# A change to a kernel

A Trainium2 kernel in raw Bass. Each change is traced through the code before it is run; then its result is given, and at the end why.

## The inputs

From the reference program:

~~~python
D_MODEL = 1024
BATCH = 1
SEQ = 2048
DEPTH = 1
DEC_BATCH = 1
DEC_SEQ = 64
PAST_LEN = 1024
CHUNK = 64
A_HEADS = 6
A_HEAD_DIM = 64
A_WIDTH = A_HEADS * A_HEAD_DIM
A_PAST_CHUNKS = 8
A_PAST_ROWS = A_PAST_CHUNKS * CHUNK
A_BAND = A_PAST_ROWS + CHUNK
A_REL_MIN = -(CHUNK - 1)
A_REL_MAX = 128
A_REL_SIZE = A_REL_MAX - A_REL_MIN + 1
ATT_SCALE = A_HEAD_DIM ** -0.5
B_HEADS = 6
B_HEAD_DIM = 64
B_WIDTH = B_HEADS * B_HEAD_DIM
B_GROUPS = 2
B_HPG = B_HEADS // B_GROUPS
B_STATE = 128
B_CONV = 4
B_CONV_DIM = B_WIDTH + 2 * B_GROUPS * B_STATE
SSD_CHUNK = 128
C_GROUPS = 4
C_GROUP_DIM = 64
C_WIDTH = C_GROUPS * C_GROUP_DIM
C_CHUNK = 128
D_MIX = A_WIDTH + B_WIDTH + C_WIDTH
IN_SIZES = (A_WIDTH, A_WIDTH, A_WIDTH, B_WIDTH, B_CONV_DIM, B_HEADS, C_WIDTH, C_WIDTH)
N_IN = 3 * A_WIDTH + B_WIDTH + B_CONV_DIM + B_HEADS + 2 * C_WIDTH
D_FF = 2816
FFN_CONV = 3
DN_ALPHA = (2 * DEPTH) ** 0.25
DN_BETA = (8 * DEPTH) ** -0.25
LN_EPS = 1e-5
RMS_EPS = 1e-5
~~~

The reference program's inputs, by name, type and shape:

~~~text
x_prompt: float32 [1, 2048, 1024]
x_sample: float32 [1, 64, 1024]
cache_attn_k: float32 [1, 1, 512, 6, 64]
cache_attn_v: float32 [1, 1, 512, 6, 64]
state_ssm: float32 [1, 1, 6, 64, 128]
state_ssm_conv: float32 [1, 1, 3, 896]
state_ffn_conv: float32 [1, 1, 2, 5632]
ln_in_g: float32 [1024]
ln_in_b: float32 [1024]
w_in: float32 [1, 1024, 2950]
attn_rel_bias: float32 [1, 6, 192]
ssm_conv_w: float32 [1, 4, 896]
ssm_conv_b: float32 [1, 896]
ssm_dt_bias: float32 [1, 6]
ssm_a_log: float32 [1, 6]
ssm_d: float32 [1, 6]
gmlp_w: float32 [1, 4, 128, 128]
gmlp_b: float32 [1, 4, 128]
mix_norm_g: float32 [1, 1024]
w_out: float32 [1, 1024, 1024]
ln1_g: float32 [1, 1024]
ln1_b: float32 [1, 1024]
ffn_w_in: float32 [1, 1024, 5632]
ffn_conv_w: float32 [1, 3, 5632]
ffn_conv_b: float32 [1, 5632]
ffn_w_out: float32 [1, 2816, 1024]
ln2_g: float32 [1, 1024]
ln2_b: float32 [1, 1024]
~~~

## The kernel

This version passes the check below. Parts that the changes do not touch are left out, as marked.

~~~python
from contextlib import ExitStack
import concourse.bass as bass
from concourse import mybir
F32 = mybir.dt.float32
F32R = mybir.dt.float32r
ALU = mybir.AluOpType
ACT = mybir.ActivationFunctionType
P = 128
D = 1024
KD = D // P
SEQ = 2048
NSMP = 64
# ... lines 13 to 24 left out
KF = DFF // P
# ... lines 26 to 33 left out
def wait_if(eng, sem, value):
    if not isinstance(value, int) or value > 0:
        eng.wait_ge(sem, value)
def alone(eng):
    eng.nop(nofuse=True)
# ... lines 39 to 44 left out
class Place:
    def __init__(self, nc, ctx, stage):
        self.nc, self.ctx, self.stage = nc, ctx, stage
    def sb(self, name, shape, dt=F32):
        return self.ctx.enter_context(self.nc.sbuf_tensor(f"{self.stage}_{name}", shape, dt))
    def here(self):
        return -(-self.nc.sbuf_base // 32) * 32
    def over(self, name, at, shape, dt=F32):
        return self.nc.alloc_sbuf_tensor_at(f"{self.stage}_{name}", shape, dt, offset=at)
    def ps(self, name, shape):
        return self.ctx.enter_context(self.nc.psum_tensor(f"{self.stage}_{name}", shape, F32))
    def sem(self, name):
        return self.nc.alloc_semaphore(f"{self.stage}_{name}")
# ... lines 58 to 68 left out
def project_rows(nc, d):
    with nc.cleanup_on_exit(), ExitStack() as ctx:
# ... lines 71 to 73 left out
        NW = 1024 + HEADS + CW
        w_raw = m.sb("w_raw", [P, KD, NW])
        w_hi, w_lo = m.sb("w_hi", [P, KD, NW], F32R), m.sb("w_lo", [P, KD, NW], F32R)
# ... lines 77 to 87 left out
        w_loaded = [m.sem(f"w_loaded{k}") for k in range(KD)]
        w_hi_done, w_lo_done = m.sem("w_hi_done"), m.sem("w_lo_done")
# ... lines 90 to 99 left out
        def half(t):
# ... lines 101 to 109 left out
        with nc.Block() as block:
# ... lines 111 to 150 left out
                def step(t, p, i):
                    if not isinstance(t, int) or t + 2 <= NT:
                        pool.wait_ge(xg_done, t + 1)
                        alone(pool)
                        load_x(t + 2, p)
# ... lines 156 to 243 left out
                def step(t, p, i):
                    n = n_rows(t)
                    if not isinstance(t, int) or t + 1 <= NT:
                        lo(t + 1, 1 - p)
                    if not isinstance(t, int) or t + 2 <= NT:
                        norm(t + 2, p, i + 1)
                    dve.wait_ge(y_done, t + 1)
                    dve.wait_ge(act_out_done, t + 1)
                    if not (isinstance(t, int) and t < 2):
                        dve.wait_ge(y_stored[p], 64 * i)
                    dve.tensor_copy(v_out[:n, p, :], ps_y[:n, p, 0, 0:AW])
                    dve.tensor_copy(dt_out[:n, p, :HEADS], ps_y[:n, p, 2, 0:HEADS]).then_inc(vdt_done, 1)
                tiles(dve, step)
            @block.tensor
            def _(pe):
                pe.wait_ge(ident_done, 1)
                def turn(t, p):
# ... lines 261 to 293 left out
def project_features(nc, d):
    with nc.cleanup_on_exit(), ExitStack() as ctx:
# ... lines 296 to 301 left out
        W = 2 * AW + XBC
        w_raw = m.sb("w_raw", [P, 4, W])
        w_hi, w_lo = m.sb("w_hi", [P, KD, W], F32R), m.sb("w_lo", [P, KD, W], F32R)
# ... lines 305 to 313 left out
        w_loaded = [m.sem(f"w_loaded{k}") for k in range(4)]
        w_hi_done, w_lo_done = m.sem("w_hi_done"), m.sem("w_lo_done")
# ... lines 316 to 346 left out
        with nc.Block() as block:
            @block.sync
            def _(sp):
                for k in range(KD):
                    if k in (1, 3):
                        ks = half_features(k // 2)
# ... lines 353 to 359 left out
                def step(g, p, i):
                    n = width(g)
                    for j in range(NQK):
                        sp.wait_ge(qk_lo_done, NQK * g + j + 1)
                        alone(sp)
                        rows = slice(j * P, (j + 1) * P)
                        sp.dma_start(d["qk_hi"][rows, gcols(g)], qk_hi[:, j % 2, :n].bitcast(F32)).then_inc(qk_stored[j % 2], 16)
                        sp.dma_start(d["qk_lo"][rows, gcols(g)], qk_lo[:, j % 2, :n].bitcast(F32)).then_inc(qk_stored[j % 2], 16)
                    for j in range(NXBC):
                        sp.wait_ge(silu_done, NXBC * g + j + 1)
                        alone(sp)
                        sp.dma_start(d["xbc_t"][:, j, gcols(g)], conv_out[:, j % 2, :n]).then_inc(xbc_stored[j % 2], 16)
# ... lines 372 to 405 left out
                def step(g, p, i):
                    if not isinstance(g, int) or g + 2 <= NG:
                        pool.wait_ge(xt_lo_done, g + 2)
                        alone(pool)
                        load_xt(g + 2, p)
# ... lines 411 to 417 left out
            def _(act):
                for k in range(KD):
                    act.wait_ge(w_loaded[k % 4], 32 * (k // 4 + 1))
                    act.copy(w_hi[:, k, :], w_raw[:, k % 4, :]).then_inc(w_hi_done, 1)
                    if k in (0, 3):
                        ks = half_features(k // 3)
                        act.wait_ge(first_xt_loaded[k // 3], 16)
                        act.copy(xt_hi[:, 0, ks, :], xt[:, 0, ks, :]).then_inc(xt_hi_done, 1)
                def split_hi(g, p, i):
                    n = width(g)
                    act.wait_ge(xt_loaded[p], 16 * (i + p))
                    wait_if(act, y_done, NM * (g - 1))
                    act.copy(xt_hi[:, p, :, :n], xt[:, p, :, :n]).then_inc(xt_hi_done, 1)
# ... lines 431 to 462 left out
            def _(dve):
                for k in range(KD):
# ... lines 465 to 467 left out
                    if k in (0, 3):
                        ks = half_features(k // 3)
# ... lines 470 to 472 left out
                def split_lo(g, p):
                    n = width(g)
                    dve.wait_ge(xt_hi_done, g + 2)
                    dve.tensor_tensor(xt_lo[:, p, :, :n], xt[:, p, :, :n], xt_hi[:, p, :, :n].bitcast(F32),
                                      ALU.subtract).then_inc(xt_lo_done, 1)
# ... lines 478 to 566 left out
def attention(nc, d):
    with nc.cleanup_on_exit(), ExitStack() as ctx:
# ... lines 569 to 589 left out
        s_done, biased, ntop_done, exp_done = m.sem("s_done"), m.sem("biased"), m.sem("ntop_done"), m.sem("exp_done")
# ... lines 591 to 597 left out
        def tiles(eng, step, before_last=None):
# ... lines 599 to 610 left out
        def heads(eng, step, before_last=None):
            def tile_step(before, cur, after, p):
                for h in range(HEADS):
                    prev = (cur, p, h - 1) if h else (before, 1 - p, HEADS - 1) if before else None
                    nxt, nxt2 = [(cur, p, x) if x < HEADS else (after, 1 - p, x - HEADS) if after else None
# ... lines 616 to 618 left out
        def tile_count(b, p, each, ahead=0):
            return each * (b.t // 2 + ahead) if isinstance(b.t, int) else each // 2 * (b.t - p) + each * ahead
        with nc.Block() as block:
# ... lines 622 to 639 left out
                def step(before, cur, after, p):
                    if after is not None:
                        wait_if(sp, s_done, HEADS * cur.t)
                        alone(sp) if not isinstance(cur.t, int) else None
                        load(after, 1 - p)
# ... lines 645 to 673 left out
                def step(before, cur, after, p):
                    if before is not None:
                        store_o(before, 1 - p)
# ... lines 677 to 728 left out
                def step(prev, cur, nxt, nxt2):
                    if nxt2:
                        add_bias(nxt2)
                    take_rest(cur)
                    if prev:
                        normalise(prev)
# ... lines 735 to 767 left out
                def step(prev, cur, nxt, nxt2):
                    if nxt:
                        exp(nxt)
                    take_pt(cur)
# ... lines 772 to 777 left out
            def _(pe):
# ... lines 779 to 803 left out
                def turn(x):
# ... lines 805 to 835 left out
                def step(prev, cur, nxt, nxt2):
                    if nxt2:
                        score(nxt2)
                    turn(cur)
                    if prev:
                        out(prev)
# ... lines 842 to 864 left out
def ssd_and_gmlp(nc, d):
    with nc.cleanup_on_exit(), ExitStack() as ctx:
# ... lines 867 to 915 left out
        with nc.Block() as block:
# ... lines 917 to 933 left out
                def step(t, b, p, i):
                    n = n_rows(t)
                    sp.wait_ge(oc_done, t + 1)
                    alone(sp)
                    sp.dma_start(d["mixed"][tile_rows(t), 2 * AW:], oc[:n, p, :]).then_inc(o_stored[p], 16)
                    sp.wait_ge(ob_done, t + 1)
                    alone(sp)
                    sp.dma_start(d["mixed"][tile_rows(t), AW:2 * AW], ob[:n, p, :]).then_inc(o_stored[p], 16)
                    if not isinstance(t, int) or t + 4 <= NT:
                        load(t + 4, b)
# ... lines 944 to 978 left out
                def step(t, b, p, i):
                    if not isinstance(t, int) or t + 1 <= NT:
                        scale(t + 1, 1 - p)
                    back(t, b, p, i)
# ... lines 983 to 1009 left out
                def step(t, b, p, i):
                    if not isinstance(t, int) or t + 1 <= NT:
                        front(t + 1, 1 - p)
# ... lines 1013 to 1017 left out
            def _(dve):
# ... lines 1019 to 1061 left out
                def differences(t, p):
# ... lines 1063 to 1192 left out
def mix_out(nc, d):
    with nc.cleanup_on_exit(), ExitStack() as ctx:
        m = Place(nc, ctx, "mo")
        segs = [(0, AW), (AW, AW), (2 * AW, CW)]
        w_raw = m.sb("w_raw", [P, KD, D])
        w_hi, w_lo = m.sb("w_hi", [P, KD, D], F32R), m.sb("w_lo", [P, KD, D], F32R)
# ... lines 1199 to 1207 left out
        w_loaded = [m.sem(f"w_loaded{k}") for k in range(KD)]
        w_hi_done, w_lo_done, vec_loaded, g_mix_loaded = m.sem("w_hi_done"), m.sem("w_lo_done"), m.sem("vec_loaded"), m.sem("g_mix_loaded")
# ... lines 1210 to 1212 left out
        m_turned, m_hi_done, m_lo_done, mm_done = m.sem("m_turned"), m.sem("m_hi_done"), m.sem("m_lo_done"), m.sem("mm_done")
# ... lines 1214 to 1231 left out
        with nc.Block() as block:
# ... lines 1233 to 1252 left out
                def step(t, p, i):
                    if exists(t, 2):
                        load_mx(t + 2, p)
                    if exists(t, 2):
                        load_x(t + 2, p)
# ... lines 1258 to 1275 left out
                def step(t, p, i):
                    n = n_rows(t)
                    if not (isinstance(t, int) and t == NT):
                        pool.wait_ge(y_done, t + 1)
                        alone(pool)
                        pool.dma_start(d["x1_rows"][tile_rows(t), :], y[:n, p, :]).then_inc(y_stored[p], 16)
                    if not (isinstance(t, int) and t == 0):
                        store_yt(t - 1, 1 - p)
# ... lines 1284 to 1319 left out
                def step(t, p, i):
                    n = n_rows(t)
                    if exists(t, 1):
                        hi_m(t + 1, 1 - p)
                    if exists(t, 2):
                        squares(t + 2, p, i + 1)
                    act.wait_ge(var_done, t + 1)
                    act.activation(sd[:n, 1:2], sd[:n, 0:1], ACT.Sqrt).then_inc(sd_done, 1)
                    if not (isinstance(t, int) and t == 0):
                        take_yt(t - 1, 1 - p, i - 1 + p)
# ... lines 1330 to 1332 left out
            def _(dve):
# ... lines 1334 to 1363 left out
                def step(t, p, i):
# ... lines 1365 to 1384 left out
                    dve.tensor_scalar(sd[:n, 0:1], mv[:n, 1:2], EPS, None, ALU.add).then_inc(var_done, 1)
# ... lines 1386 to 1390 left out
                    dve.scalar_tensor_tensor(out=y[:n, p, :], in0=y[:n, p, :], scalar=mv[:n, 0:1], in1=g_ln[:n, :],
                                             op0=ALU.subtract, op1=ALU.mult).then_inc(gain_done, 1)
                    dve.wait_ge(gain_done, t + 1)
                    dve.scalar_tensor_tensor(out=y[:n, p, :], in0=y[:n, p, :], scalar=rs[:n, :], in1=b_ln[:n, :],
                                             op0=ALU.mult, op1=ALU.add).then_inc(y_done, 1)
                tiles(dve, step)
            @block.tensor
            def _(pe):
# ... lines 1399 to 1414 left out
                def step(t, p, i):
# ... lines 1416 to 1425 left out
                    if first:
                        for k in range(KD):
                            if k == 6:
                                turn_m(1, 1)
                            pe.wait_ge(w_lo_done, k + 1)
# ... lines 1431 to 1436 left out
                    last.then_inc(mm_done, 1)
# ... lines 1438 to 1441 left out
def ffn_up(nc, d):
    with nc.cleanup_on_exit(), ExitStack() as ctx:
        m = Place(nc, ctx, "fu")
        H = 2
        NQ = 3
        PW = 704
        KH = KD // 2
        WX = 356
        MT = 2 * KF
        NU = NQ * KF
        LASTP = SEQ - 2 * PW - 354
        GAP = H + LASTP
        SMP = GAP + H
        ORDER = (1, 2, 6, 5, 7, 3, 4)
# ... lines 1456 to 1468 stand in the diff
        vecs, states = m.sb("vecs", [P, 6, MT]), m.sb("states", [P, 4, MT])
# ... lines 1470 to 1476 left out
        xb_zeroed, rest_loaded = m.sem("xb_zeroed"), m.sem("rest_loaded")
# ... lines 1478 to 1483 stand in the diff
                                                              m.sem("gate_done"), m.sem("h_done"))
# ... lines 1485 to 1487 left out
        def width(q):
            return 354 if q == NQ - 1 else 352
        def units(eng, body):
            for q in range(NQ):
# ... lines 1492 to 1498 left out
        def is_first(q, j):
            return q == 0 and isinstance(j, int) and j == 0
        def before(q, j):
            return (q - 1, KF - 1) if isinstance(j, int) and j == 0 else (q, j - 1)
        def ahead(q, j, n):
            if isinstance(j, int) and j + n >= KF:
                return (q + 1, j + n - KF) if q + 1 < NQ else None
# ... lines 1506 to 1511 stand in the diff
            return (a[:, :, m_:m_ + 1] if isinstance(m_, int) else a[:, :, bass.ds(m_, 1)]).rearrange("p a b -> p (a b)")
        with nc.Block() as block:
            @block.sync
            def _(sp):
                def load_raw(q, j, p):
                    for half in range(2):
                        at = j * P + half * DFF
                        cols = slice(at, at + P) if isinstance(at, int) else bass.ds(at, P)
                        sp.dma_start(w_raw[:, p, half], d["ffn_w_in"][:, cols].rearrange("(k p) c -> p k c", p=P)).then_inc(raw_loaded[p], 16)
                def x_block(slot, ks, g, q, done):
                    r = PW * q + 352 * g + (2 if g and q == NQ - 1 else 0)
                    if g and q == NQ - 1:
                        sp.dma_start(xb[:, slot, :, 0:GAP], d["x1t"][:, ks, r - H:SEQ]).then_inc(done, 16)
                        sp.dma_start(xb[:, slot, :, SMP:SMP + NSMP], d["x1t"][:, ks, SEQ:ROWS]).then_inc(done, 16)
                    elif r == 0:
                        sp.dma_start(xb[:, slot, :, H:H + 352], d["x1t"][:, ks, 0:352]).then_inc(done, 16)
                    else:
                        sp.dma_start(xb[:, slot, :, 0:H + width(q)], d["x1t"][:, ks, r - H:r + width(q)]).then_inc(done, 16)
                def load_x(q):
                    lo_k, hi_k = slice(0, KH), slice(KH, KD)
# ... lines 1532 to 1542 left out
                load_raw(0, 1, 1)
                def store_h(q, j):
                    u = KF * q + j
                    k = slice(j, j + 1) if isinstance(j, int) else bass.ds(j, 1)
# ... lines 1547 to 1549 left out
                    alone(sp)
                    if q < NQ - 1:
                        sp.dma_start(d["h_t"][:, k, r0 + n:r0 + 2 * n].rearrange("p a c -> p (a c)"), val1[:, :n]).then_inc(h_stored[1], 16)
                    else:
                        sp.dma_start(d["h_t"][:, k, r0 + n:SEQ].rearrange("p a c -> p (a c)"), val1[:, :LASTP]).then_inc(h_stored[1], 16)
                        sp.dma_start(d["h_t"][:, k, SEQ:ROWS].rearrange("p a c -> p (a c)"), val1[:, GAP:GAP + NSMP]).then_inc(h_stored[1], 16)
# ... lines 1556 to 1576 stand in the diff
                sp.dma_start(d["prompt_ffn_conv"].rearrange("c (m p) -> (c m) p", p=P), states_t[:, 0, :]).then_inc(states_stored, 16)
                sp.dma_start(d["sample_ffn_conv"].rearrange("c (m p) -> (c m) p", p=P), states_t[:, 1, :]).then_inc(states_stored, 16)
                sp.wait_ge(states_stored, 32)
            def loaded_x(q):
                return 16 * (q + 1), (32 * (q + 1) if q < NQ - 1 else 32 * q + 64)
            def differences(eng, q):
                n = H + width(q)
                b11, b21, b12, b22 = (xb[:, s, :, :n] for s in (X_B11, X_B21, X_T1, X_B22))
                t1, t2, t3, t4 = (xb[:, s, :, :n] for s in (X_T1, X_T2, X_T3, X_T4))
                def t3_step():
# ... lines 1587 to 1589 left out
                    eng.wait_ge(xb_zeroed, 2 if q == NQ - 1 else 1)
                    if q:
                        eng.wait_ge(x_lo_done, 7 * q)
                    eng.tensor_tensor(t3, b22, b12, ALU.subtract).then_inc(t_done, 1)
                def t1_step():
                    eng.wait_ge(t_done, 4 * q + 1)
                    eng.tensor_tensor(t1, b12, b11, ALU.subtract).then_inc(t_done, 1)
                def t2_step():
                    eng.wait_ge(t_done, 4 * q + 2)
                    eng.tensor_tensor(t2, b22, t1, ALU.subtract).then_inc(t_done, 1)
                def t4_step():
                    eng.wait_ge(t_done, 4 * q + 3)
                    eng.tensor_tensor(t4, b21, t2, ALU.subtract).then_inc(t_done, 1)
                return t3_step, t1_step, t2_step, t4_step
            @block.gpsimd
# ... lines 1605 to 1624 stand in the diff
                    pool.wait_ge(conv_done, 4 * u + 3)
                    pool.wait_ge(gate_done, 2 * u + 2)
# ... lines 1627 to 1662 stand in the diff
                        act.copy(w_hi[:, p, W_A22], w_raw[:, p, 1, KH:]).then_inc(w_hi_done, 1)
                def split_x_hi(q, slot):
                    n = H + width(q)
                    if slot < 2:
                        act.wait_ge(xb_loaded[slot], 16 * (q + 1))
                        act.wait_ge(xb_zeroed, 1)
                    else:
                        act.wait_ge(t_done, 4 * q + {X_T2: 3, X_T1: 2, X_T3: 1, X_B22: 1, X_T4: 4}[slot])
                    if q:
                        act.wait_ge(mm_done, 7 * (KF * q - 1) + slot + 1)
                    act.copy(x_hi[:, slot, :, :n], xb[:, slot, :, :n]).then_inc(x_hi_done, 1)
                def tap0(q, j, which, out, src):
                    n = width(q)
                    mt = j + KF * (which in (1, 3))
                    alone(act)
                    act.activation(out, src[:, 0:n], ACT.Identity, bias=one(vecs[:, 3, :], mt), scale=one(vecs[:, 0, :], mt)).then_inc(tap0_done, 1)
                def tap0_c21(q, j):
                    u = KF * q + j
                    act.wait_ge(mm_done, 7 * u + 7)
# ... lines 1682 to 1686 left out
                def silu_c12(q, j):
                    u = KF * q + j
# ... lines 1689 to 1704 stand in the diff
                act.wait_ge(vec_done, 1)
                def body(q, j, p):
# ... lines 1707 to 1709 left out
                    nxt = ahead(q, j, 1)
                    turn = isinstance(j, int) and j == KF - 1 and q + 1 < NQ
                    if not is_first(q, j):
                        parity_of[0] = 1 - p
                        tap0_c21(*before(q, j))
                    act.wait_ge(mm_done, 7 * u + 1)
                    act.copy(p1[:, :w], ps_a[:, p, :w]).then_inc(copy_done, 1)
                    if not is_first(q, j):
# ... lines 1718 to 1725 stand in the diff
                        split_x_hi(q + 1, 1)
                    act.wait_ge(add_done, 3 * u + 1)
                    wait_if(act, h_done, 2 * (u - 2) + 2)
# ... lines 1729 to 1742 stand in the diff
                    wait_if(act, h_stored[1], stored1(u, q))
                    if q == NQ - 1:
# ... lines 1745 to 1752 stand in the diff
                    if q == NQ - 1:
                        act.wait_ge(gap_done, 2 * (u - KF * q) + 2)
                        keep_states(c12, j)
                    tap0(q, j, 0, gate1[:, :n], c12)
                    if turn:
                        split_x_hi(q + 1, 5)
                        split_x_hi(q + 1, 6)
                def keep_states(src, mt):
                    for e in range(2):
                        at = GAP - 2 + e
                        both = states[:, e:4:2, mt:mt + 1] if isinstance(mt, int) else states[:, e:4:2, bass.ds(mt, 1)]
                        last = act.copy(both.rearrange("p a b -> p (a b)"), src[:, at:SMP + NSMP:SMP + NSMP - GAP])
# ... lines 1765 to 1767 left out
                tap0_c21(NQ - 1, KF - 1)
                silu_c12(NQ - 1, KF - 1)
                act.wait_ge(states_turned, 1)
                act.copy(states_t[:, 0, :], ps_v[0:2 * MT, 0:P]).then_inc(states_done, 1)
# ... lines 1772 to 1783 stand in the diff
                        dve.tensor_tensor(w_lo[:, p, s], w_sum[:, p, s], w_hi[:, p, s].bitcast(F32),
                                          ALU.subtract).then_inc(w_lo_done, 1)
                    else:
                        dve.tensor_tensor(w_lo[:, p, W_A22], w_raw[:, p, 1, KH:], w_hi[:, p, W_A22].bitcast(F32),
                                          ALU.subtract).then_inc(w_lo_done, 1)
                def split_x_lo(q, slot):
                    n = H + width(q)
                    dve.wait_ge(x_hi_done, 7 * q + slot + 1)
                    dve.tensor_tensor(x_lo[:, slot, :, :n], xb[:, slot, :, :n], x_hi[:, slot, :, :n].bitcast(F32),
                                      ALU.subtract).then_inc(x_lo_done, 1)
                def taps(q, j, order, out, src):
# ... lines 1795 to 1798 left out
                    dve.scalar_tensor_tensor(out=out, in0=src[:, 1:1 + n], scalar=one(vecs[:, 1, :], mt), in1=out, op0=ALU.mult,
                                             op1=ALU.add).then_inc(tap1_done, 1)
                    dve.wait_ge(tap1_done, 4 * u + order)
# ... lines 1802 to 1820 stand in the diff
                    u = KF * q + j
                    dve.wait_ge(add_done, 3 * u + order)
                    dve.tensor_copy(dst[:, GAP:SMP], two(vecs[:, 4:6, :], mt)).then_inc(gap_done, 1)
                def body(q, j, p):
# ... lines 1825 to 1827 left out
                    nxt = ahead(q, j, 1)
                    turn = isinstance(j, int) and j == KF - 1 and q + 1 < NQ
                    if not is_first(q, j):
                        b = before(q, j)
# ... lines 1832 to 1848 stand in the diff
                    if q == NQ - 1:
# ... lines 1850 to 1864 stand in the diff
                units(dve, body)
                taps(NQ - 1, KF - 1, 3, gate1[:, :width(NQ - 1)], c12)
                taps(NQ - 1, KF - 1, 4, val0[:, :width(NQ - 1)], ps_a[:, 1])
            @block.tensor
            def _(pe):
# ... lines 1870 to 1873 left out
                last.then_inc(vec_turned, 1)
                pe.wait_ge(vec_done, 1)
# ... lines 1876 to 1881 stand in the diff
                    for k in range(KH):
                        wh, wl, xh, xl = w_hi[:, p, slot, k, :], w_lo[:, p, slot, k, :], x_hi[:, slot, k, :n], x_lo[:, slot, k, :n]
                        pe.matmul(out, wh, xh, start=first and k == 0, stop=False, skip_group_check=True)
                        pe.matmul(out, wh, xl, start=False, stop=False, skip_group_check=True)
                        last = pe.matmul(out, wl, xh, start=False, stop=k == KH - 1, skip_group_check=True)
# ... lines 1887 to 1907 stand in the diff
                pe.wait_ge(state_done, 2 * KF)
# ... lines 1909 to 1912 left out
def ffn_down(nc, d):
    with nc.cleanup_on_exit(), ExitStack() as ctx:
# ... lines 1915 to 1918 left out
        w_hi, w_lo = m.sb("w_hi", [P, KF, D], F32R), m.sb("w_lo", [P, KF, D], F32R)
        h_raw = m.sb("h_raw", [P, RING, PK, P])
        h_hi, h_lo = m.sb("h_hi", [P, RING, PK, P], F32R), m.sb("h_lo", [P, RING, PK, P], F32R)
        NRAW = 4
# ... lines 1923 to 1926 left out
        w_loaded = [m.sem(f"w_loaded{k}") for k in range(NRAW)]
        w_hi_done, w_lo_done, vec_loaded = m.sem("w_hi_done"), m.sem("w_lo_done"), m.sem("vec_loaded")
# ... lines 1929 to 1960 left out
        with nc.Block() as block:
            @block.sync
            def _(sp):
                def load_w(k):
                    if k >= NRAW:
                        sp.wait_ge(w_hi_done, k - NRAW + 1)
                        sp.wait_ge(w_lo_done, k - NRAW + 1)
                    sp.dma_start(raw[:, k % NRAW, :], d["ffn_w_out"][k * P:(k + 1) * P, :]).then_inc(w_loaded[k % NRAW], 16)
                def load_piece(t, c):
# ... lines 1970 to 1972 left out
                    sp.dma_start(h_raw[:, x.slot, :, :x.n], d["h_t"][:, PK * c:PK * (c + 1), tile_rows(t)]).then_inc(h_loaded[x.slot], 16)
# ... lines 1974 to 1987 left out
                def step(t, p, i):
                    for c in range(NPC):
                        load_piece(t, c)
                        if c == 8:
                            sp.wait_ge(y_stored[p], 16 * i)
                            alone(sp)
                            load_x(t, p)
# ... lines 1995 to 2006 left out
                def step(t, p, i):
                    store(t - 1, 1 - p)
# ... lines 2009 to 2024 left out
                def step(t, p, i):
                    for c in range(NPC):
                        hi(Piece(t, c))
                        if c == 1 and is_tile(t, 2):
                            root(0)
                        if c == 4:
                            root(t - 1)
# ... lines 2032 to 2077 left out
                def step(t, p, i):
                    for c in range(NPC):
                        lo(Piece(t, c))
                        if is_tile(t, 2) and c == 0:
                            norm(0, 0, 0)
                        if is_tile(t, 2) and c == 1:
                            finish(0, 0)
                        if c == 2:
                            norm(t - 1, 1 - p, i - 1 + p)
                        if c == 5:
                            finish(t - 1, 1 - p)
# ... lines 2089 to 2105 left out
                def step(t, p, i):
                    if not (isinstance(t, int) and t < 4):
                        pe.wait_ge(sum_done, t - 1)
                    for c in range(NPC):
                        multiply(Piece(t, c), p)
# ... lines 2111 to 2140 left out
    d.update({name: nc.dram_tensor(name, shape, dt, kind="Internal").ap() for name, shape, dt in SCRATCH})
# ... lines 2142 to 2153 left out
~~~

## The check

Each version is built for the chip and then run in the instruction-level simulator with its race detector on. The run must end, and the outputs must be finite and agree with the reference within bounds. A version can fail by a data race, a semaphore race, a deadlock, NaN or inf, wrong values, a read of memory that it has not written, or a refusal by the build. The simulator fills memory that was never written with NaN and refuses most reads of bytes that still belong to an earlier tile.

## Change 1, to the kernel above

~~~diff
--- before.py
+++ after.py
@@ -1456,13 +1456,16 @@
         SLOT = {p: i for i, p in enumerate(ORDER)}
         X_B11, X_B21, X_T2, X_T1, X_T3, X_B22, X_T4 = range(7)
         W_A11, W_A12, W_S2, W_S1, W_S3, W_S4, W_A22 = range(7)
+        CHUNK_OF = (0, 0, 1, 1, 2, 2, 3)
+        CHUNKS = [slice(W_A11, W_A12 + 1), slice(W_S2, W_S1 + 1), slice(W_S3, W_S4 + 1), slice(W_A22, W_A22 + 1)]
         xb = m.sb("xb", [P, 7, KH, WX])
         x_hi, x_lo = m.sb("x_hi", [P, 7, KH, WX], F32R), m.sb("x_lo", [P, 7, KH, WX], F32R)
         w_raw = m.sb("w_raw", [P, 2, 2, KD, P])
-        w_hi = m.sb("w_hi", [P, 2, 7, KH, P], F32R)
-        w_lo_at = m.here()
-        w_lo = m.sb("w_lo", [P, 2, 7, KH, P], F32R)
-        w_sum = m.over("w_sum", w_lo_at, [P, 2, 7, KH, P])
+        w_at = m.here()
+        w = m.sb("w", [P, 2, 7, 2, KH, P], F32R)
+        w_hi, w_lo = w[:, :, :, 0], w[:, :, :, 1]
+        w_sum = m.over("w_sum", w_at, [P, 2, 7, 2, KH, P])[:, :, :, 1]
+        w_split = nc.dram_tensor("fu_w_split", (KF, 7, P, 2 * KH * P), F32, kind="Internal").ap()
         part = m.sb("part", [P, 3, WX])
         c = m.sb("c", [P, 3, WX])
         gate0, gate1, val0, val1 = (m.sb("gate0", [P, 2, 354]), m.sb("gate1", [P, 354]), m.sb("val0", [P, 354]), m.sb("val1", [P, 354]))
@@ -1478,6 +1481,8 @@
         xb_loaded = [m.sem("xb_loaded0"), m.sem("xb_loaded1")]
         t_done, x_hi_done, x_lo_done = m.sem("t_done"), m.sem("x_hi_done"), m.sem("x_lo_done")
         raw_loaded = [m.sem("raw_loaded0"), m.sem("raw_loaded1")]
+        w_stored = [m.sem("w_stored0"), m.sem("w_stored1")]
+        w_loaded = [[m.sem(f"w_loaded{p}_{i}") for i in range(7)] for p in range(2)]
         s_done, w_hi_done, w_lo_done = m.sem("s_done"), m.sem("w_hi_done"), m.sem("w_lo_done")
         mm_done, copy_done, add_done, gap_done = m.sem("mm_done"), m.sem("copy_done"), m.sem("add_done"), m.sem("gap_done")
         tap0_done, tap1_done, conv_done, gate_done, h_done = (m.sem("tap0_done"), m.sem("tap1_done"), m.sem("conv_done"),
@@ -1506,6 +1511,10 @@
             return (q, j + n)
         def stored1(u, q):
             return 16 * u if q < NQ - 1 else 32 * u - 16 * KF * (NQ - 1)
+        def raws(j, p):
+            return 16 * (j - p) + 32
+        def stores(j, p):
+            return 32 * (j - p)
         def one(a, m_):
             return a[:, m_:m_ + 1] if isinstance(m_, int) else a[:, bass.ds(m_, 1)]
         def two(a, m_):
@@ -1556,21 +1565,45 @@
                     sp.wait_ge(h_done, 2 * u + 2)
                     alone(sp)
                     sp.dma_start(d["h_t"][:, k, r0:r0 + n].rearrange("p a c -> p (a c)"), val0[:, :n]).then_inc(h_stored[0], 16)
+                def split_rows(j, slots):
+                    k = slice(j, j + 1) if isinstance(j, int) else bass.ds(j, 1)
+                    return w_split[k, slots].rearrange("a s p c -> p (a s) c")
+                def store_w(j, p, chunk):
+                    sp.wait_ge(w_lo_done, 4 * j + chunk + 1)
+                    alone(sp)
+                    s = CHUNKS[chunk]
+                    sp.dma_start(split_rows(j, s), w[:, p, s].bitcast(F32).rearrange("p s h k c -> p s (h k c)")).then_inc(w_stored[p], 16)
+                def load_w(q, j, p, slot):
+                    sp.wait_ge(mm_done, 7 * (KF * q + j - 2) + slot + 1)
+                    alone(sp)
+                    sp.dma_start(w[:, p, slot:slot + 1].bitcast(F32).rearrange("p s h k c -> p s (h k c)"),
+                                 split_rows(j, slice(slot, slot + 1))).then_inc(w_loaded[p][slot], 16)
+                for chunk in range(4):
+                    store_w(0, 0, chunk)
                 def body(q, j, p):
-                    u = KF * q + j
-                    nxt = ahead(q, j, 2)
-                    if nxt:
-                        sp.wait_ge(w_lo_done, 4 * u + 4)
-                        sp.wait_ge(s_done, 4 * u + 4)
+                    nxt2 = ahead(q, j, 2)
+                    last_two = isinstance(j, int) and j >= KF - 2
+                    if q == 0 and not last_two:
+                        sp.wait_ge(w_lo_done, 4 * j + 4)
+                        sp.wait_ge(s_done, 4 * j + 4)
                         alone(sp)
-                        load_raw(*nxt, p)
-                    if not is_first(q, j):
-                        store_h(*before(q, j))
+                        load_raw(*nxt2, p)
+                    if q == 0 and last_two:
+                        sp.wait_ge(w_stored[p], 64 * (KF // 2))
+                    for i in range(7):
+                        if q == 0 and i < 4 and not (isinstance(j, int) and j == KF - 1):
+                            store_w(j + 1, 1 - p, i)
+                        if nxt2 and nxt2[0] >= 1:
+                            load_w(*nxt2, p, i)
+                        if i == 3 and not is_first(q, j):
+                            store_h(*before(q, j))
                     if isinstance(j, int) and j == 1 and q + 1 < NQ:
                         sp.wait_ge(x_lo_done, 7 * (q + 1))
                         load_x(q + 1)
                 units(sp, body)
                 store_h(NQ - 1, KF - 1)
+                for p in range(2):
+                    sp.wait_ge(w_stored[p], 64 * (KF // 2))
                 sp.wait_ge(h_stored[0], 16 * NU)
                 sp.wait_ge(h_stored[1], stored1(NU, NQ - 1))
                 sp.wait_ge(states_done, 2)
@@ -1605,20 +1638,6 @@
             def _(pool):
                 pool.memset(xb[:, X_B11:X_B21 + 1, :, 0:H], 0.0).then_inc(xb_zeroed, 1)
                 make_identity(pool, ident, zero_done, ident_done)
-                def sums(q, j, p, steps):
-                    u = KF * q + j
-                    a11, a12, a21, a22 = (w_raw[:, p, half, ks, :] for half in range(2) for ks in (slice(0, KH), slice(KH, KD)))
-                    s1, s2, s3, s4 = (w_sum[:, p, s] for s in (W_S1, W_S2, W_S3, W_S4))
-                    if 0 in steps:
-                        pool.wait_ge(raw_loaded[p], 32 * ((KF // 2) * q + (j - p) // 2 + 1) if isinstance(j, int) else (KF * q + j - p) * 16 + 32)
-                        wait_if(pool, mm_done, 7 * (u - 1))
-                        pool.tensor_tensor(s1, a21, a22, ALU.add).then_inc(s_done, 1)
-                        pool.wait_ge(s_done, 4 * u + 1)
-                        pool.tensor_tensor(s2, s1, a11, ALU.subtract).then_inc(s_done, 1)
-                        pool.wait_ge(s_done, 4 * u + 2)
-                        pool.tensor_tensor(s4, a12, s2, ALU.subtract).then_inc(s_done, 1)
-                    if 1 in steps:
-                        pool.tensor_tensor(s3, a11, a21, ALU.subtract).then_inc(s_done, 1)
                 def products_h(q, j, p):
                     u = KF * q + j
                     n = width(q)
@@ -1627,36 +1646,28 @@
                     pool.tensor_tensor(val1[:, :n], val1[:, :n], gate1[:, :n], ALU.mult).then_inc(h_done, 1)
                     pool.wait_ge(conv_done, 4 * u + 4)
                     pool.tensor_tensor(val0[:, :n], val0[:, :n], gate0[:, p, :n], ALU.mult).then_inc(h_done, 1)
-                sums(0, 0, 0, (0, 1))
                 def body(q, j, p):
-                    nxt = ahead(q, j, 1)
-                    if nxt:
-                        sums(*nxt, 1 - p, (0,))
                     if not is_first(q, j):
                         products_h(*before(q, j), 1 - p)
-                    if nxt:
-                        sums(*nxt, 1 - p, (1,))
-                    if isinstance(j, int) and j == KF - 2 and q + 1 < NQ:
-                        if q + 1 == NQ - 1:
-                            pool.wait_ge(x_lo_done, 7 * (q + 1))
-                            pool.memset(xb[:, X_T1, :, GAP:SMP], 0.0)
-                            pool.memset(xb[:, X_T1, :, SMP + NSMP:], 0.0)
-                            pool.memset(xb[:, X_B22, :, GAP:SMP], 0.0)
-                            pool.memset(xb[:, X_B22, :, SMP + NSMP:], 0.0).then_inc(xb_zeroed, 1)
-                        for step in differences(pool, q + 1):
-                            step()
+                    if isinstance(j, int) and j == KF - 2 and q + 2 == NQ:
+                        pool.wait_ge(x_lo_done, 7 * (q + 1))
+                        pool.memset(xb[:, X_T1, :, GAP:SMP], 0.0)
+                        pool.memset(xb[:, X_T1, :, SMP + NSMP:], 0.0)
+                        pool.memset(xb[:, X_B22, :, GAP:SMP], 0.0)
+                        pool.memset(xb[:, X_B22, :, SMP + NSMP:], 0.0).then_inc(xb_zeroed, 1)
                 units(pool, body)
                 products_h(NQ - 1, KF - 1, 1)
             @block.scalar
             def _(act):
-                def split_hi(q, j, p, chunk):
-                    u = KF * q + j
+                def split_hi(j, p, chunk):
                     if chunk == 0:
-                        act.wait_ge(raw_loaded[p], 32 * ((KF // 2) * q + (j - p) // 2 + 1) if isinstance(j, int) else (KF * q + j - p) * 16 + 32)
-                        wait_if(act, mm_done, 7 * (u - 1))
-                        act.copy(w_hi[:, p, W_A11:W_A12 + 1].rearrange("p a k c -> p (a k) c"), w_raw[:, p, 0]).then_inc(w_hi_done, 1)
+                        act.wait_ge(raw_loaded[p], raws(j, p))
+                        wait_if(act, mm_done, 7 * (j - 1))
+                        if not (isinstance(j, int) and j < 2):
+                            act.wait_ge(w_stored[p], stores(j, p))
+                        act.copy(w_hi[:, p, W_A11:W_A12 + 1], w_raw[:, p, 0].rearrange("p (a k) c -> p a k c", a=2)).then_inc(w_hi_done, 1)
                     elif chunk < 3:
-                        act.wait_ge(s_done, 4 * u + 2 + chunk)
+                        act.wait_ge(s_done, 4 * j + 2 + chunk)
                         s = slice(W_S2, W_S1 + 1) if chunk == 1 else slice(W_S3, W_S4 + 1)
                         act.copy(w_hi[:, p, s], w_sum[:, p, s]).then_inc(w_hi_done, 1)
                     else:
@@ -1689,16 +1700,16 @@
                     n = width(q)
                     act.wait_ge(conv_done, 4 * u + 3)
                     act.activation(gate1[:, :n], gate1[:, :n], ACT.Silu).then_inc(gate_done, 1)
-                split_hi(0, 0, 0, 0)
+                split_hi(0, 0, 0)
                 for slot in range(2):
                     split_x_hi(0, slot)
-                split_hi(0, 0, 0, 1)
+                split_hi(0, 0, 1)
                 split_x_hi(0, 2)
                 split_x_hi(0, 3)
-                split_hi(0, 0, 0, 2)
+                split_hi(0, 0, 2)
                 split_x_hi(0, 4)
                 split_x_hi(0, 5)
-                split_hi(0, 0, 0, 3)
+                split_hi(0, 0, 3)
                 split_x_hi(0, 6)
                 act.wait_ge(vec_turned, 1)
                 act.copy(vecs[:].rearrange("p a b -> p (a b)"), ps_v[:, 0:6 * MT]).then_inc(vec_done, 1)
@@ -1718,8 +1729,8 @@
                         silu_c12(*before(q, j))
                     if turn:
                         split_x_hi(q + 1, 0)
-                    if nxt:
-                        split_hi(*nxt, 1 - p, 0)
+                    if nxt and nxt[0] == 0:
+                        split_hi(nxt[1], 1 - p, 0)
                     act.wait_ge(mm_done, 7 * u + 3)
                     act.copy(u2[:, :w], ps_a[:, p, :w]).then_inc(copy_done, 1)
                     if turn:
@@ -1729,14 +1740,14 @@
                     tap0(q, j, 0, gate0[:, p, :n], c11)
                     act.wait_ge(mm_done, 7 * u + 4)
                     act.copy(p5[:, :w], ps_c[:, p, :w]).then_inc(copy_done, 1)
-                    if nxt:
-                        split_hi(*nxt, 1 - p, 1)
+                    if nxt and nxt[0] == 0:
+                        split_hi(nxt[1], 1 - p, 1)
                     if turn:
                         split_x_hi(q + 1, 2)
                     act.wait_ge(conv_done, 4 * u + 1)
                     act.activation(gate0[:, p, :n], gate0[:, p, :n], ACT.Silu).then_inc(gate_done, 1)
-                    if nxt:
-                        split_hi(*nxt, 1 - p, 2)
+                    if nxt and nxt[0] == 0:
+                        split_hi(nxt[1], 1 - p, 2)
                     if turn:
                         split_x_hi(q + 1, 3)
                     act.wait_ge(add_done, 3 * u + 2)
@@ -1745,8 +1756,8 @@
                         act.wait_ge(gap_done, 2 * (u - KF * q) + 1)
                         keep_states(c22, j + KF)
                     tap0(q, j, 1, val1[:, :n], c22)
-                    if nxt:
-                        split_hi(*nxt, 1 - p, 3)
+                    if nxt and nxt[0] == 0:
+                        split_hi(nxt[1], 1 - p, 3)
                     if turn:
                         split_x_hi(q + 1, 4)
                     act.wait_ge(add_done, 3 * u + 3)
@@ -1772,12 +1783,26 @@
                 act.copy(states_t[:, 1, :], ps_v[0:2 * MT, P:2 * P]).then_inc(states_done, 1)
             @block.vector
             def _(dve):
-                def split_lo(q, j, p, chunk):
-                    u = KF * q + j
-                    dve.wait_ge(w_hi_done, 4 * u + chunk + 1)
+                def sums(j, p, steps):
+                    a11, a12, a21, a22 = (w_raw[:, p, half, ks, :] for half in range(2) for ks in (slice(0, KH), slice(KH, KD)))
+                    s1, s2, s3, s4 = (w_sum[:, p, s] for s in (W_S1, W_S2, W_S3, W_S4))
+                    if 0 in steps:
+                        dve.wait_ge(raw_loaded[p], raws(j, p))
+                        wait_if(dve, mm_done, 7 * (j - 1))
+                        if not (isinstance(j, int) and j < 2):
+                            dve.wait_ge(w_stored[p], stores(j, p))
+                        dve.tensor_tensor(s1, a21, a22, ALU.add).then_inc(s_done, 1)
+                        dve.wait_ge(s_done, 4 * j + 1)
+                        dve.tensor_tensor(s2, s1, a11, ALU.subtract).then_inc(s_done, 1)
+                        dve.wait_ge(s_done, 4 * j + 2)
+                        dve.tensor_tensor(s4, a12, s2, ALU.subtract).then_inc(s_done, 1)
+                    if 1 in steps:
+                        dve.tensor_tensor(s3, a11, a21, ALU.subtract).then_inc(s_done, 1)
+                def split_lo(j, p, chunk):
+                    dve.wait_ge(w_hi_done, 4 * j + chunk + 1)
                     if chunk == 0:
-                        dve.tensor_tensor(w_lo[:, p, W_A11:W_A12 + 1].rearrange("p a k c -> p (a k) c"), w_raw[:, p, 0],
-                                          w_hi[:, p, W_A11:W_A12 + 1].bitcast(F32).rearrange("p a k c -> p (a k) c"),
+                        dve.tensor_tensor(w_lo[:, p, W_A11:W_A12 + 1], w_raw[:, p, 0].rearrange("p (a k) c -> p a k c", a=2),
+                                          w_hi[:, p, W_A11:W_A12 + 1].bitcast(F32),
                                           ALU.subtract).then_inc(w_lo_done, 1)
                     elif chunk < 3:
                         s = slice(W_S2, W_S1 + 1) if chunk == 1 else slice(W_S3, W_S4 + 1)
@@ -1802,19 +1827,21 @@
                     dve.scalar_tensor_tensor(out=out, in0=src[:, 2:2 + n], scalar=one(vecs[:, 2, :], mt), in1=out, op0=ALU.mult,
                                              op1=ALU.add).then_inc(conv_done, 1)
                 steps = differences(dve, 0)
-                split_lo(0, 0, 0, 0)
+                sums(0, 0, (0,))
+                split_lo(0, 0, 0)
                 split_x_lo(0, 0)
                 split_x_lo(0, 1)
                 for step in steps[0:3]:
                     step()
-                split_lo(0, 0, 0, 1)
+                split_lo(0, 0, 1)
+                sums(0, 0, (1,))
                 split_x_lo(0, 2)
                 steps[3]()
                 split_x_lo(0, 3)
-                split_lo(0, 0, 0, 2)
+                split_lo(0, 0, 2)
                 split_x_lo(0, 4)
                 split_x_lo(0, 5)
-                split_lo(0, 0, 0, 3)
+                split_lo(0, 0, 3)
                 split_x_lo(0, 6)
                 dve.wait_ge(vec_done, 1)
                 def sample_state(q, j, order, dst, mt):
@@ -1832,17 +1859,27 @@
                         nb = width(b[0])
                         taps(*b, 3, gate1[:, :nb], c12)
                         taps(*b, 4, val0[:, :nb], ps_a[:, 1 - p])
-                    if nxt:
-                        split_lo(*nxt, 1 - p, 0)
+                    if turn:
+                        for step in differences(dve, q + 1)[2:]:
+                            step()
+                    if isinstance(j, int) and j == KF - 2 and q + 1 < NQ:
+                        for step in differences(dve, q + 1)[:2]:
+                            step()
+                    split = nxt and nxt[0] == 0
+                    if split:
+                        sums(nxt[1], 1 - p, (0,))
+                        split_lo(nxt[1], 1 - p, 0)
                     dve.wait_ge(mm_done, 7 * u + 2)
                     dve.wait_ge(copy_done, 3 * u + 1)
                     dve.tensor_tensor(c11[:, :w], p1[:, :w], ps_b[:, p, :w], ALU.add).then_inc(add_done, 1)
                     if turn:
                         split_x_lo(q + 1, 0)
                         split_x_lo(q + 1, 1)
+                    if split:
+                        sums(nxt[1], 1 - p, (1,))
                     taps(q, j, 1, gate0[:, p, :n], c11)
-                    if nxt:
-                        split_lo(*nxt, 1 - p, 1)
+                    if split:
+                        split_lo(nxt[1], 1 - p, 1)
                     dve.wait_ge(mm_done, 7 * u + 5)
                     dve.wait_ge(copy_done, 3 * u + 3)
                     dve.tensor_tensor(c22[:, :w], p5[:, :w], ps_a[:, p, :w], ALU.add).then_inc(add_done, 1)
@@ -1850,15 +1887,15 @@
                         sample_state(q, j, 2, c22, j + KF)
                     if turn:
                         split_x_lo(q + 1, 2)
-                    if nxt:
-                        split_lo(*nxt, 1 - p, 2)
+                    if split:
+                        split_lo(nxt[1], 1 - p, 2)
                     dve.wait_ge(mm_done, 7 * u + 6)
                     dve.tensor_tensor(c12[:, :w], u2[:, :w], ps_c[:, p, :w], ALU.add).then_inc(add_done, 1)
                     if q == NQ - 1:
                         sample_state(q, j, 3, c12, j)
                     taps(q, j, 2, val1[:, :n], c22)
-                    if nxt:
-                        split_lo(*nxt, 1 - p, 3)
+                    if split:
+                        split_lo(nxt[1], 1 - p, 3)
                     if turn:
                         for slot in range(3, 7):
                             split_x_lo(q + 1, slot)
@@ -1876,6 +1913,10 @@
                 def product(q, j, p, which, bank, first):
                     slot = SLOT[which]
                     n = H + width(q)
+                    if q == 0:
+                        pe.wait_ge(w_lo_done, 4 * j + CHUNK_OF[slot] + 1)
+                    else:
+                        pe.wait_ge(w_loaded[p][slot], 8 * (KF * (q - 1) + j - p) + 16)
                     if isinstance(j, int) and j == 0:
                         pe.wait_ge(x_lo_done, 7 * q + slot + 1)
                     out = bank[:, p, :n]
@@ -1887,21 +1928,17 @@
                     last.then_inc(mm_done, 1)
                 def body(q, j, p):
                     u = KF * q + j
-                    pe.wait_ge(w_lo_done, 4 * u + 1)
                     wait_if(pe, conv_done, 4 * (u - 2) + 4)
                     product(q, j, p, 1, ps_a, True)
                     wait_if(pe, add_done, 3 * (u - 2) + 1)
                     product(q, j, p, 2, ps_b, True)
-                    pe.wait_ge(w_lo_done, 4 * u + 2)
                     pe.wait_ge(copy_done, 3 * u + 1)
                     product(q, j, p, 6, ps_a, False)
                     product(q, j, p, 5, ps_c, True)
-                    pe.wait_ge(w_lo_done, 4 * u + 3)
                     pe.wait_ge(copy_done, 3 * u + 2)
                     product(q, j, p, 7, ps_a, False)
                     pe.wait_ge(copy_done, 3 * u + 3)
                     product(q, j, p, 3, ps_c, False)
-                    pe.wait_ge(w_lo_done, 4 * u + 4)
                     pe.wait_ge(add_done, 3 * u + 2)
                     product(q, j, p, 4, ps_a, False)
                 units(pe, body)
~~~

### Trace

1. Inventory, in diff order.
- Layout: `w` [P,2,7,2,KH,P] replaces separate `w_hi`/`w_lo`. `w_sum` overlays the lo half. DRAM `w_split` and `CHUNKS`, `CHUNK_OF` are added.
- Semaphores: `w_stored[2]`, `w_loaded[2][7]`; helpers `raws`, `stores`.
- SP: `store_w`, `load_w`, `split_rows`; the body is reordered, with `store_h` now inside a loop over `i`. Tail waits are added.
- Pool: `sums` and `differences` are removed; the memsets and `products_h` stay.
- ACT: `split_hi` runs only for q = 0 and waits on `w_stored`.
- DVE: takes over `sums` and the later `differences`; `split_lo` runs only for q = 0.
- PE: per-product waits on `w_lo_done` (q = 0) or `w_loaded` (q > 0); the body's `w_lo_done` waits are removed.

2. Layout and space. `w` takes 2·7·2·4·128·4 = 57344 bytes per partition, and the two old tensors took 28672 each, so the sum is unchanged. `w_sum` has the same shape and offset as `w`, indexed `[:, :, :, 1]`, so `w_sum[:, p, s]` is exactly the bytes of `w_lo[:, p, s]`. `w_lo = w_sum - w_hi` is in place, element on element. The copy of `w_raw[:, p, 0]` viewed as (a k) gives [P,2,4,128] on both sides. The DMA pair is [P, ns, 1024] on each side, with the partition in dim 0. Shapes agree.

3. Prologue. Could ACT and DVE block each other? DVE `sums(0, 0, (0,))` takes `s_done` to 3, and ACT chunk 1 waits 2 + 1 = 3. DVE `sums(0, 0, (1,))` takes it to 4, after `split_lo(0, 0, 1)`. ACT chunk 2 waits 4, after x slots 2 and 3, which need `t_done` 3 and 2. Those come from `steps[0:3]`, ahead of that point on DVE. `steps[3]` gives the fourth `t_done` for slot 6. The prologue runs through.

4. SP before the body issues `store_w(0, 0, 0..3)`, waiting `w_lo_done` 1..4, all produced by the DVE prologue. No wait on later work is involved.

5. Unit 0 on SP (j = 0, p = 0). `w_lo_done` 4 and `s_done` 4 hold, and raw for j = 2 is loaded into slot 0. Then `store_w(1, 1, i)` waits `w_lo_done` 5..8, from DVE in unit 0. On ACT, `stored1(0, 0)` = 0, so `wait_if(act, h_stored[1], stored1(u, q))` is empty. `tap0` for `val1` runs, chunk 3 of j = 1 is split, and DVE brings `w_lo_done` to 8. `is_first` is true, so no `store_h` is issued, and unit 0 finishes.

6. Unit 1 on SP (j = 1, p = 1). The head waits `w_lo_done` ≥ 8 and `s_done` ≥ 8, both met by unit 0's work. In the loop, i = 0, 1, 2 run `store_w(2, 0, i)`, waiting 9, 10, 11. At i = 3 the order is `store_w(j + 1, 1 - p, i)`, waiting `w_lo_done` ≥ 4·2 + 3 + 1 = 12, and only afterwards `if i == 3 and not is_first(q, j): store_h(*before(q, j))`. Does reaching 12 require that `store_h(0, 0)`?

7. Following 12 back. The twelfth `w_lo_done` is DVE `split_lo(2, 0, 3)`, whose first line is `dve.wait_ge(w_hi_done, 4 * j + chunk + 1)`, that is 12. The twelfth `w_hi_done` is ACT `split_hi(2, 0, 3)`. In ACT's unit 1 body that call stands after `tap0(q, j, 1, val1[:, :n], c22)`, and before that tap ACT has `wait_if(act, h_stored[1], stored1(u, q))`. With u = 1 and q = 0 this is 16·1 = 16.

8. Who raises `h_stored[1]` to 16? Its increments are the `val1` DMAs in `store_h`, on SP only. The first is `store_h(0, 0)`, which SP issues in unit 1 after `store_w(2, 0, 3)`. The semaphore starts at 0 and unit 0 issued none. So SP waits for `w_lo_done` 12, DVE for `w_hi_done` 12, ACT for `h_stored[1]` 16, and that needs SP to pass its wait.

9. Is there a way out? The engines' program streams advance in order, so SP's blocked wait holds back its later DMA and ACT's wait holds back `split_hi`. DVE cannot supply the count earlier: increments 9..11 are chunks 0 to 2 and the twelfth is chunk 3. In the old body SP waited only `w_lo_done` ≥ 4·1 + 4 = 8 before `load_raw`, then called `store_h`, so the cycle was absent. The new store of the next unit's chunk 3 ahead of `store_h` creates it. If unit 1 is a loop iteration with a symbolic j, the values are the same.

10. Anything earlier in unit 0 or 1? `sums(1, 1, (0,))` writes slots 3, 2, 5 of the other parity, first use, after `raws(1, 1)` = 32. `raws(2, 0)` = 34 + 0 - 2 + 32 - ... is corrected in the next step.

11. `raws(2, 0)` = 16·2 + 32 = 64, two loads of 32 on slot 0. `stores(2, 0)` = 64, the four stores of j = 0. `mm_done` ≥ 7 covers unit 0's products before parity 0 is overwritten. Both reuse hazards are closed, so no race comes before the stall.

12. PE waits. For q = 0, slots 0..6 wait chunks 0,0,1,1,2,2,3, matching the removed waits. For q ≥ 1, `w_loaded` ≥ 8·(22(q−1)+j−p)+16, which is 16 at q = 1, j = 0 and 32 at j = 2: one 16 per load of that parity and slot.

13. Hand-over to q = 1. `w_stored[p]` ≥ 64·11 = 704 is eleven units of four stores, all issued by then, and orders the DRAM writes before the reads. `load_w(1, 0, 0, slot)` waits `mm_done` 140 + slot + 1, the last product reading that slot. This part is sound, but is not reached.

14. Weighing. The cycle SP → DVE → ACT → SP in unit 1 of the first pass of `ffn_up` rests on printed lines and fixed counts, and is certain on every schedule. No build rule or race was found ahead of it. The forecast is a deadlock, with SP held at `w_lo_done` ≥ 12 and ACT at `h_stored[1]` ≥ 16.

Verdict before the run: it deadlocks (chance of passing: 3 in 100).

### Result

The version deadlocked.

~~~text
DeadlockException: Deadlock detected!
simulate(): machine quiescent with 8 timeline(s) still parked — deadlock:
  Core 0: DVE waits for ACT, ACT waits for SP, SP waits for DVE.
  The program has branches, so an instruction said to be still to come may never run.
  Core 0: DVE is stuck at I-13515 (TensorScalarPtr, kernel.py:1824): fu_tap0_done (Sem137) is 5 and must be >= 6. ACT I-12415 (Activation, kernel.py:1689) would add 1, but comes 1 instruction after I-12414, where ACT is stuck; 66 more instructions would add to it.
  Core 0: ACT is stuck at I-12414 (EventSemaphore, just before kernel.py:1689): fu_h_stored1 (Sem144) is 0 and must be >= 16. SP I-11297 (DMACopy, kernel.py:1561) would add 16, but comes 3 instructions after I-11293, where SP is stuck; 23 more instructions would add to it.
  Core 0: SP is stuck at I-11293 (EventSemaphore, just before kernel.py:1575): fu_w_lo_done (Sem132) is 11 and must be >= 12. DVE I-13519 (TensorTensor, kernel.py:1812) would add 1, but comes 2 instructions after I-13515, where DVE is stuck; 12 more instructions would add to it.
  Core 0: PE is stuck at I-14752 (RegisterAlu, just before kernel.py:1925): fu_copy_done (Sem134) is 6 and must be >= 7. ACT I-12456 (TensorCopy, kernel.py:1727) would add 1, but comes 13 instructions after I-12414, where ACT is stuck; 47 more instructions would add to it.
  ... the rest is left out
~~~

## Trying a fix

Steps 6 to 8 found this cycle. In the message SP waits for `fu_w_lo_done` 12 and has 11, ACT waits for `fu_h_stored1` 16 and has 0, and DVE waits for `fu_tap0_done` 6 and has 5. The repair is to issue `store_h` ahead of the fourth `store_w`.

~~~diff
--- before.py
+++ after.py
@@ -1592,10 +1592,10 @@
                         sp.wait_ge(w_stored[p], 64 * (KF // 2))
                     for i in range(7):
+                        if i == 3 and not is_first(q, j):
+                            store_h(*before(q, j))
                         if q == 0 and i < 4 and not (isinstance(j, int) and j == KF - 1):
                             store_w(j + 1, 1 - p, i)
                         if nxt2 and nxt2[0] >= 1:
                             load_w(*nxt2, p, i)
-                        if i == 3 and not is_first(q, j):
-                            store_h(*before(q, j))
                     if isinstance(j, int) and j == 1 and q + 1 < NQ:
                         sp.wait_ge(x_lo_done, 7 * (q + 1))
~~~

`store_h` needs only the previous unit's products, whose taps and silu stand early in the body, so `h_stored[1]` can reach 16 before chunk 3 is split. What precedes it, chunks 0 to 2 and `mm_done` up to 7u + 4, does not need ACT past its `h_stored[1]` wait. Counts and space stay as they were. The remaining risk is a fault in the unreached passes, where the reloads from `w_split` and the moved `differences` run; their printed waits agree. Chance of passing: 87 in 100.

The patched version passed the check.

The pass confirms that the ring is gone and that the reloads of the later passes agree with the check; the patched version was not run on a chip. The patch cures the fault. It gives up a little freedom: in the units that reload weights, which are the last two of q = 0 and those of later passes except the last two of q = 2, the `load_w` of slot 3 now also stands behind `store_h`, a place this deadlock did not test. The forecast's "`mm_done` up to 7u + 4" is false: slots 0 to 2 stand ahead of `store_h`, so it is 7u + 3. Its claim that `store_h` needs only the previous unit's products rests in part on left-out lines, since the waits ahead of the `val1` store in `store_h` are not printed.

## Why change 1 failed

The rule comes from the message and the code: a cycle of waits in which each needs the next can never be satisfied. Before the change SP waited ahead of `store_h` for weights whose sums and split were made in the previous unit, which no unissued store held up. A chip would hang too, since the Trainium skill's page on debugging hangs names unsatisfiable semaphore waits as a cause.

The trace in hindsight. Steps 6 to 9 decided it. Step 8 is false in one link: "DVE for `w_hi_done` 12". DVE is parked earlier, in the taps of `c22`, on `tap0_done` 5 of 6, two instructions before the `w_lo_done` increment. Both waits lead to ACT's same blocked point, so the cycle stands. The `tap0_done` wait itself is likely in the left-out lines of `taps`, but the call `taps(q, j, 2, ...)` ahead of `split_lo` is printed. Step 9's "waited only `w_lo_done`" is also false: the old body waited for `s_done` ≥ 8 as well before `load_raw`, but that too needs only sums made one unit earlier. Step 10's expression for `raws(2, 0)` is garbled and breaks off at "- ..."; the helper gives 16·2 + 32 = 64, as step 11 says. The stop in unit 1 left step 13's hand-over not run; the patched version keeps those lines and passed.

To carry over. When a wait is put ahead of an existing instruction on one in-order queue, trace what the new wait needs through every engine, and check that nothing it needs depends on the instruction now behind it.
